# Deferred accumulation of the streamed adaLN weights, with retimed output-projection catch-up and last feature columns of the second FFN

A Trainium2 kernel in Tile, reviewed for correctness before it was run.

## The reference

~~~python
import jax, jax.numpy as jnp
from jax import lax
import numpy as np
D_MODEL = 2048
BATCH = 1
SEQ = 256
DEPTH = 1
N_FOX_HEADS = 8
FOX_HEAD_DIM = D_MODEL // 16
FOX_WIDTH = N_FOX_HEADS * FOX_HEAD_DIM
N_MLSTM_HEADS = 4
MLSTM_V_DIM = D_MODEL // 8
MLSTM_QK_DIM = MLSTM_V_DIM // 2
MLSTM_WIDTH = N_MLSTM_HEADS * MLSTM_V_DIM
MLSTM_QK_WIDTH = N_MLSTM_HEADS * MLSTM_QK_DIM
MIX_WIDTH = FOX_WIDTH + MLSTM_WIDTH
CONV_WIDTH = 4
D_FF = ((8 * D_MODEL // 3 + 255) // 256) * 256
Q_BLOCK = 128
MLSTM_CHUNK = 64
N_ADA = 9
ALPHA = (2 * DEPTH) ** 0.25
BETA = (8 * DEPTH) ** -0.25
LN_EPS = 1e-5
COL_FOX_Q = 0
COL_FOX_K = COL_FOX_Q + FOX_WIDTH
COL_FOX_V = COL_FOX_K + FOX_WIDTH
COL_FOX_F = COL_FOX_V + FOX_WIDTH
COL_MLSTM_Q = COL_FOX_F + N_FOX_HEADS
COL_MLSTM_K = COL_MLSTM_Q + MLSTM_QK_WIDTH
COL_MLSTM_V = COL_MLSTM_K + MLSTM_QK_WIDTH
COL_MLSTM_I = COL_MLSTM_V + MLSTM_WIDTH
COL_MLSTM_F = COL_MLSTM_I + N_MLSTM_HEADS
COL_MLSTM_O = COL_MLSTM_F + N_MLSTM_HEADS
IN_WIDTH = COL_MLSTM_O + MLSTM_WIDTH
kernel_name = 'hymba_fox_mlstm_macaron_deepnorm_adaln'
def _layernorm(x, g=None, b=None):
    xf = x.astype(jnp.float32)
    mu = xf.mean(-1, keepdims=True)
    var = jnp.square(xf - mu).mean(-1, keepdims=True)
    y = (xf - mu) * lax.rsqrt(var + LN_EPS)
    if g is not None:
        y = y * g + b
    return y.astype(x.dtype)
def _modulate(x, shift, scale):
    return _layernorm(x) * (1 + scale) + shift
def _swiglu(h, w_in, w_out):
    gate, up = jnp.split(h @ w_in, 2, axis=-1)
    return (jax.nn.silu(gate) * up) @ w_out
def _fox_attention(q, k, v, log_f):
    B, S = q.shape[:2]
    scale = FOX_HEAD_DIM ** -0.5
    qh = jnp.swapaxes(q, 1, 2)
    kh = jnp.swapaxes(k, 1, 2)
    vh = jnp.swapaxes(v, 1, 2)
    F = jnp.cumsum(jnp.swapaxes(log_f, 1, 2), axis=-1)
    key_pos = jnp.arange(S)
    def block(i):
        start = i * Q_BLOCK
        qb = lax.dynamic_slice_in_dim(qh, start, Q_BLOCK, axis=2)
        Fq = lax.dynamic_slice_in_dim(F, start, Q_BLOCK, axis=2)
        logits = (jnp.einsum('bhqd,bhkd->bhqk', qb, kh).astype(jnp.float32) * scale
                  + Fq[..., :, None] - F[..., None, :])
        q_pos = start + jnp.arange(Q_BLOCK)
        mask = key_pos[None, :] <= q_pos[:, None]
        p = jax.nn.softmax(jnp.where(mask, logits, -jnp.inf), axis=-1).astype(vh.dtype)
        return jnp.einsum('bhqk,bhkd->bhqd', p, vh)
    out = lax.map(block, jnp.arange(S // Q_BLOCK))
    return jnp.transpose(out, (1, 0, 3, 2, 4)).reshape(B, S, FOX_WIDTH)
def _causal_dwconv(u, w, b):
    S = u.shape[1]
    up = jnp.pad(u, ((0, 0), (CONV_WIDTH - 1, 0), (0, 0)))
    return sum(w[j] * up[:, j:j + S] for j in range(CONV_WIDTH)) + b
def _mlstm(q, k, v, i_pre, log_f):
    B, S, H, dk = q.shape
    dv = v.shape[-1]
    L = MLSTM_CHUNK
    nc = S // L
    def chunks4(a):
        return jnp.transpose(a.reshape(B, nc, L, H, a.shape[-1]), (1, 0, 3, 2, 4))
    def chunks3(a):
        return jnp.transpose(a.reshape(B, nc, L, H), (1, 0, 3, 2))
    causal = jnp.tril(jnp.ones((L, L), dtype=bool))
    def step(carry, xs):
        C, n, m = carry
        qc, kc, vc, ic, fc = xs
        b = jnp.cumsum(fc, axis=-1)
        dlog = jnp.where(causal, b[..., :, None] - b[..., None, :] + ic[..., None, :], -jnp.inf)
        m_inter = b + m[..., None]
        m_t = jnp.maximum(m_inter, dlog.max(-1))
        s = jnp.einsum('bhtd,bhsd->bhts', qc, kc).astype(jnp.float32) * jnp.exp(dlog - m_t[..., None])
        inter = jnp.exp(m_inter - m_t)
        num = (inter[..., None] * jnp.einsum('bhtd,bhdv->bhtv', qc, C)
               + jnp.einsum('bhts,bhsv->bhtv', s, vc))
        den = inter * jnp.einsum('bhtd,bhd->bht', qc, n) + s.sum(-1)
        h = num / jnp.maximum(jnp.abs(den), jnp.exp(-m_t))[..., None]
        bL = b[..., -1]
        wlog = bL[..., None] - b + ic
        m_new = jnp.maximum(bL + m, wlog.max(-1))
        decay = jnp.exp(bL + m - m_new)
        wk = kc * jnp.exp(wlog - m_new[..., None])[..., None]
        C_new = decay[..., None, None] * C + jnp.einsum('bhsd,bhsv->bhdv', wk, vc)
        n_new = decay[..., None] * n + wk.sum(2)
        return (C_new, n_new, m_new), h
    init = (jnp.zeros((B, H, dk, dv), jnp.float32),
            jnp.zeros((B, H, dk), jnp.float32),
            jnp.zeros((B, H), jnp.float32))
    xs = (chunks4(q), chunks4(k), chunks4(v), chunks3(i_pre), chunks3(log_f))
    _, h = lax.scan(step, init, xs)
    return jnp.transpose(h, (1, 0, 3, 2, 4)).reshape(B, S, H, dv)
def _token_mixer(h, w_in, fox_f_bias, mlstm_conv_w, mlstm_conv_b, mlstm_i_bias,
                 mlstm_f_bias, mlstm_norm_g, w_out):
    B, S, _ = h.shape
    z = h @ w_in
    fq = z[..., COL_FOX_Q:COL_FOX_K].reshape(B, S, N_FOX_HEADS, FOX_HEAD_DIM)
    fk = z[..., COL_FOX_K:COL_FOX_V].reshape(B, S, N_FOX_HEADS, FOX_HEAD_DIM)
    fv = z[..., COL_FOX_V:COL_FOX_F].reshape(B, S, N_FOX_HEADS, FOX_HEAD_DIM)
    fox_logf = jax.nn.log_sigmoid((z[..., COL_FOX_F:COL_MLSTM_Q] + fox_f_bias).astype(jnp.float32))
    y_fox = _fox_attention(fq, fk, fv, fox_logf)
    qk = jax.nn.silu(_causal_dwconv(z[..., COL_MLSTM_Q:COL_MLSTM_V], mlstm_conv_w, mlstm_conv_b))
    mq = qk[..., :MLSTM_QK_WIDTH].reshape(B, S, N_MLSTM_HEADS, MLSTM_QK_DIM)
    mk = qk[..., MLSTM_QK_WIDTH:].reshape(B, S, N_MLSTM_HEADS, MLSTM_QK_DIM) * (MLSTM_QK_DIM ** -0.5)
    mv = z[..., COL_MLSTM_V:COL_MLSTM_I].reshape(B, S, N_MLSTM_HEADS, MLSTM_V_DIM)
    m_i = (z[..., COL_MLSTM_I:COL_MLSTM_F] + mlstm_i_bias).astype(jnp.float32)
    m_logf = jax.nn.log_sigmoid((z[..., COL_MLSTM_F:COL_MLSTM_O] + mlstm_f_bias).astype(jnp.float32))
    hm = _mlstm(mq, mk, mv, m_i, m_logf)
    hm = hm * lax.rsqrt(jnp.square(hm).mean(-1, keepdims=True) + LN_EPS)
    hm = hm * mlstm_norm_g.reshape(N_MLSTM_HEADS, MLSTM_V_DIM)
    o = jax.nn.sigmoid(z[..., COL_MLSTM_O:IN_WIDTH]).reshape(B, S, N_MLSTM_HEADS, MLSTM_V_DIM)
    y_mlstm = (o * hm).reshape(B, S, MLSTM_WIDTH).astype(h.dtype)
    y = jnp.concatenate([y_fox, y_mlstm], axis=-1)
    return y @ w_out
def _layer(x, c, w_ada, b_ada, ffn1_w_in, ffn1_w_out, ln1_g, ln1_b, w_in, fox_f_bias,
           mlstm_conv_w, mlstm_conv_b, mlstm_i_bias, mlstm_f_bias, mlstm_norm_g, w_out,
           ln2_g, ln2_b, ffn2_w_in, ffn2_w_out, ln3_g, ln3_b):
    ada = (jax.nn.silu(c) @ w_ada + b_ada)[:, None, :]
    sh1, sc1, g1, sh2, sc2, g2, sh3, sc3, g3 = jnp.split(ada, N_ADA, axis=-1)
    h = _swiglu(_modulate(x, sh1, sc1), ffn1_w_in, ffn1_w_out)
    x = _layernorm(ALPHA * x + 0.5 * (1 + g1) * h, ln1_g, ln1_b)
    h = _token_mixer(_modulate(x, sh2, sc2), w_in, fox_f_bias, mlstm_conv_w, mlstm_conv_b,
                     mlstm_i_bias, mlstm_f_bias, mlstm_norm_g, w_out)
    x = _layernorm(ALPHA * x + (1 + g2) * h, ln2_g, ln2_b)
    h = _swiglu(_modulate(x, sh3, sc3), ffn2_w_in, ffn2_w_out)
    x = _layernorm(ALPHA * x + 0.5 * (1 + g3) * h, ln3_g, ln3_b)
    return x
def setup_inputs(seed: int = 0) -> dict:
    key = jax.random.key(seed)
    ks = jax.random.split(key, 24)
    f32 = jnp.float32
    def nrm(k, shape, s):
        return jax.random.normal(k, shape, f32) * s
    D = D_MODEL
    return {
        'x': nrm(ks[0], (BATCH, SEQ, D), 1.0),
        'c': nrm(ks[1], (BATCH, D), 1.0),
        'w_ada': nrm(ks[2], (DEPTH, D, N_ADA * D), 0.1 * D ** -0.5),
        'b_ada': nrm(ks[3], (DEPTH, N_ADA * D), 0.01),
        'ffn1_w_in': nrm(ks[4], (DEPTH, D, 2 * D_FF), D ** -0.5),
        'ffn1_w_out': nrm(ks[5], (DEPTH, D_FF, D), BETA * D_FF ** -0.5),
        'ln1_g': 1.0 + nrm(ks[6], (DEPTH, D), 0.05),
        'ln1_b': nrm(ks[7], (DEPTH, D), 0.02),
        'w_in': nrm(ks[8], (DEPTH, D, IN_WIDTH), D ** -0.5),
        'fox_f_bias': jnp.linspace(1.0, 6.0, N_FOX_HEADS, dtype=f32)[None, :] + nrm(ks[9], (DEPTH, N_FOX_HEADS), 0.1),
        'mlstm_conv_w': nrm(ks[10], (DEPTH, CONV_WIDTH, 2 * MLSTM_QK_WIDTH), CONV_WIDTH ** -0.5),
        'mlstm_conv_b': nrm(ks[11], (DEPTH, 2 * MLSTM_QK_WIDTH), 0.02),
        'mlstm_i_bias': nrm(ks[12], (DEPTH, N_MLSTM_HEADS), 0.1),
        'mlstm_f_bias': jnp.linspace(3.0, 6.0, N_MLSTM_HEADS, dtype=f32)[None, :] + nrm(ks[13], (DEPTH, N_MLSTM_HEADS), 0.1),
        'mlstm_norm_g': 1.0 + nrm(ks[14], (DEPTH, MLSTM_WIDTH), 0.05),
        'w_out': nrm(ks[15], (DEPTH, MIX_WIDTH, D), BETA * MIX_WIDTH ** -0.5),
        'ln2_g': 1.0 + nrm(ks[16], (DEPTH, D), 0.05),
        'ln2_b': nrm(ks[17], (DEPTH, D), 0.02),
        'ffn2_w_in': nrm(ks[18], (DEPTH, D, 2 * D_FF), D ** -0.5),
        'ffn2_w_out': nrm(ks[19], (DEPTH, D_FF, D), BETA * D_FF ** -0.5),
        'ln3_g': 1.0 + nrm(ks[20], (DEPTH, D), 0.05),
        'ln3_b': nrm(ks[21], (DEPTH, D), 0.02),
    }
def reference(x, c, w_ada, b_ada, ffn1_w_in, ffn1_w_out, ln1_g, ln1_b, w_in, fox_f_bias,
              mlstm_conv_w, mlstm_conv_b, mlstm_i_bias, mlstm_f_bias, mlstm_norm_g, w_out,
              ln2_g, ln2_b, ffn2_w_in, ffn2_w_out, ln3_g, ln3_b):
    for l in range(DEPTH):
        x = _layer(x, c, w_ada[l], b_ada[l], ffn1_w_in[l], ffn1_w_out[l], ln1_g[l], ln1_b[l],
                   w_in[l], fox_f_bias[l], mlstm_conv_w[l], mlstm_conv_b[l], mlstm_i_bias[l],
                   mlstm_f_bias[l], mlstm_norm_g[l], w_out[l], ln2_g[l], ln2_b[l],
                   ffn2_w_in[l], ffn2_w_out[l], ln3_g[l], ln3_b[l])
    return x
_drawn_inputs = setup_inputs
def setup_inputs(seed=0):
    import zlib
    import numpy as np
    out = dict(_drawn_inputs(seed))
    spreads = {}
    factors = {'b_ada': 5.098,
     'mlstm_conv_b': 7.331,
     'mlstm_i_bias': 200.0,
     'mlstm_norm_g': 6.076,
     'ln2_b': 2.802,
     'ln3_b': 2.772}
    for name, (base, spread) in spreads.items():
        noise = np.random.default_rng([zlib.crc32(name.encode()), seed]).standard_normal(out[name].shape)
        drawn = base * np.exp(spread * noise) if base else spread * noise
        out[name] = __import__('jax').numpy.asarray(drawn.astype(out[name].dtype))
    for name, factor in factors.items():
        out[name] = (out[name] * factor).astype(out[name].dtype)
    return out
~~~

## The kernel before

This version passed the check below.

Parts that the change does not touch are left out, as marked.

~~~python
from contextlib import ExitStack
import concourse.bass as bass
import concourse.tile as tile
from concourse import mybir
from concourse._compat import with_exitstack
F32 = mybir.dt.float32
F32R = mybir.dt.float32r
AF = mybir.ActivationFunctionType
ALU = mybir.AluOpType
AX = mybir.AxisListType
PSUM = bass.MemoryType.PSUM
P = 128
T = 256
D = 2048
KD = D // P
DFF = 5632
KF = DFF // P
ALPHA = 2.0 ** 0.25
EPS = 1e-5
NFH = 8
NMH = 4
MV = 256
C_FQ, C_FK, C_FV = 0, 1024, 2048
C_MQ, C_MK, C_MV, C_MO = 3080, 3592, 4104, 5136
QK_SCALE = 128.0 ** -0.5
NEG = -1.0e30
class Rows:
    def __init__(self, sizes, tile_of):
        self.parts = []
        for i, n in enumerate(sizes):
            first = sum(sizes[:i])
            self.parts.append((first, first + n, tile_of(i, n)))
    def __getitem__(self, key):
        p, k, t = key
        a, b = (k.start, k.stop) if isinstance(k, slice) else (k, k + 1)
        first, tile_ = next((f, x) for f, e, x in self.parts if f <= a and b <= e)
        return tile_[p, slice(a - first, b - first) if isinstance(k, slice) else k - first, t]
@with_exitstack
def layer_kernel(
# ... lines 40 to 45 left out
):
    nc = tc.nc
    V, S, G_, PE, SP = nc.vector, nc.scalar, nc.gpsimd, nc.tensor, nc.sync
    cst = ctx.enter_context(tc.tile_pool(name="cst", bufs=1))
    wp = ctx.enter_context(tc.tile_pool(name="wp", bufs=1))
    def gap(pool, nbytes, name):
        pool.tile([P, nbytes // 4], F32, tag=name, name=name)
    wp.tile([P, 4, 520], F32, tag="raw", bufs=3, name="raw_place")
    gap(wp, 320, "gap_hi")
    wp.tile([P, 1024], F32R, tag="hi", bufs=6, name="hi_place")
    wp.tile([P, 10], F32, tag="sums", bufs=4, name="sums_place")
    wp.tile([P, 2, 3], F32, tag="nm", bufs=4, name="nm_place")
    wp.tile([P, 1024], F32R, tag="lo", bufs=6, name="lo_place")
    ap = ctx.enter_context(tc.tile_pool(name="ap", bufs=1))
    sm = ctx.enter_context(tc.tile_pool(name="sm", bufs=2))
    pm = ctx.enter_context(tc.tile_pool(name="pm", bufs=5, space=PSUM))
    pa = ctx.enter_context(tc.tile_pool(name="pa", bufs=3, space=PSUM))
    def mm_tile(name):
        return pm.tile([P, 512], F32, tag="mm", name=name)
    def aux_tile(name):
        return pa.tile([P, 512], F32, tag="aux", name=name)
    ident = cst.tile([P, P], F32, name="ident")
# ... lines 68 to 70 left out
    tri = ap.tile([P, 2 * P], F32, tag="ahi", name="tri")
# ... lines 72 to 74 left out
    trir = cst.tile([P, 2 * P], F32R, name="trir")
# ... lines 76 to 78 left out
    crow = ap.tile([KD, P], F32, tag="alo", name="crow")
    SP.dma_start(crow, c[0].rearrange("(k p) -> k p", p=P))
    res = cst.tile([P, 2, D], F32, name="res")
    for a in range(2):
        SP.dma_start(res[:, a, :], x[0, a * P:(a + 1) * P, :])
    csil = cst.tile([P, KD], F32, name="csil")
    cps = aux_tile("cps")
    PE.transpose(cps[:, :KD], crow, ident[:KD, :KD])
    S.activation(csil, cps[:, :KD], AF.Silu)
    bcol = cst.tile([P, 9, KD], F32, name="bcol")
    mhalf = cst.tile([P, 8], F32, name="mhalf")
    G_.memset(mhalf, -0.5)
    def load_bcol():
        brow = ap.tile([72, 2, P], F32, tag="ahi", name="brow")
# ... lines 93 to 99 left out
    gbias = cst.tile([P, 16], F32, name="gbias")
    hcol = cst.tile([P, 8, 6], F32, name="hcol")
    def load_mixer_smalls():
        hrow = ap.tile([6, 1024], F32, tag="acc", name="hrow")
# ... lines 104 to 117 left out
    scsh = cst.tile([P, 9, KD], F32, name="scsh")
    gate = cst.tile([P, D], F32, name="gate")
    def pair_cols(v, j):
        return w_ada[0, :, v * D:(v + 2) * D].rearrange("k (v n) -> k v n", v=2)[:, :, j * 512:(j + 1) * 512]
    def ada_acc(acc, raw, k):
        if k == 0:
            V.tensor_scalar_mul(acc, raw, csil[:, k:k + 1])
        else:
            V.scalar_tensor_tensor(out=acc, in0=raw, scalar=csil[:, k:k + 1], in1=acc,
                                   op0=ALU.mult, op1=ALU.add)
    def ada_split(acc, tag):
        ahi = ap.tile([P, 512], F32R, tag="ahi", name=f"ahi{tag}")
        alo = ap.tile([P, 512], F32R, tag="alo", name=f"alo{tag}")
        split(acc, ahi, alo)
        return ahi, alo
    def ada_sum(parts, tag):
        bc = aux_tile(f"bc{tag}")
        for i in range(2):
            PE.matmul(bc, onesr, parts[i], start=i == 0, stop=i == 1)
        return bc
    def ada_pair(v, js):
        for j in js:
            src = pair_cols(v, j)
            acc = ap.tile([P, 2, 512], F32, tag="acc", name=f"acc{v}_{j}")
            for k in range(KD):
                raw = ap.tile([P, 2, 512], F32, tag="araw", bufs=2, name=f"ar{v}_{j}_{k}")
                SP.dma_start(raw, src[k * P:(k + 1) * P])
                ada_acc(acc, raw, k)
                yield
            for i in range(2):
                parts = ada_split(acc[:, i, :], f"{v}_{j}_{i}")
                for _ in range(2):
                    yield PAUSE
                bc = ada_sum(parts, f"{v}_{j}_{i}")
                dg = ap.tile([P, 4, P], F32, tag="alo", name=f"dg{v}_{j}_{i}")
                V.tensor_tensor(out=dg, in0=bc.rearrange("p (a b) -> p a b", b=P),
                                in1=ident.unsqueeze(1).to_broadcast([P, 4, P]), op=ALU.mult)
                V.tensor_reduce(out=scsh[:, v + i, j * 4:(j + 1) * 4], in_=dg, axis=AX.X, op=ALU.add)
            cs = scsh[:, v:v + 2, j * 4:(j + 1) * 4]
            V.tensor_tensor(out=cs, in0=cs, in1=bcol[:, v:v + 2, j * 4:(j + 1) * 4], op=ALU.add)
    def ada_gate(v, s):
        for j in range(2):
            c0 = v * D + j * 1024
            acc = ap.tile([P, 1024], F32, tag="acc", name=f"acc{v}_{j}")
            for k in range(KD):
                raw = ap.tile([P, 1024], F32, tag="araw", bufs=2, name=f"ar{v}_{j}_{k}")
                SP.dma_start(raw, w_ada[0, k * P:(k + 1) * P, c0:c0 + 1024])
                ada_acc(acc, raw, k)
                yield
            G_.dma_start(gate[:, j * 1024:(j + 1) * 1024], b_ada[0:1, c0:c0 + 1024].to_broadcast([P, 1024]))
            for i in range(2):
                parts = ada_split(acc[:, i * 512:(i + 1) * 512], f"{v}_{j}_{i}")
                for _ in range(2):
                    yield PAUSE
                bc = ada_sum(parts, f"{v}_{j}_{i}")
                gs = gate[:, j * 1024 + i * 512:j * 1024 + (i + 1) * 512]
                V.scalar_tensor_tensor(out=gs, in0=bc, scalar=1.0, in1=gs, op0=ALU.add, op1=ALU.add)
                if s != 1.0:
                    V.tensor_scalar_mul(gs, gs, s)
    ada_left = {}
    PAUSE = 1
    def ada_queue(*parts):
        def gen():
            for p in parts:
                yield from p
                parts_done[0] += 1
                yield PAUSE
        ada_left["g"] = gen()
    parts_done = [0]
    owed = [0]
    def pump(n):
        owed[0] += n
        while owed[0] >= 1:
            if next(ada_left["g"], 0) is PAUSE:
                break
            owed[0] -= 1
    def need(n):
        while parts_done[0] < n and next(ada_left["g"], 0) != 0:
            owed[0] = 0
    def inv_root(dst, vv):
        G_.tensor_tensor(out=dst, in0=vv, in1=mhalf[:, :vv.shape[-1]], op=ALU.pow)
    def together(*gens):
        gens = list(gens)
        while gens:
            gens = [g for g in gens if next(g, 0) is None]
    def row_std(mv, rs, st, tag):
        V.bn_aggr(mv, st)
        yield
        V.tensor_scalar_add(mv[:, 1:2], mv[:, 1:2], EPS)
        yield
        inv_root(rs, mv[:, 1:2])
        yield
    def small(n, tag, name):
        return (wp if tag == "sums" else sm).tile([P, n], F32, tag=tag, bufs=4, name=name)
    def stat_tile(tag):
        return sm.tile([P, 4, 6], F32, tag="st", bufs=6, name=f"st_{tag}")
# ... lines 214 to 217 left out
    def modulate_both(v, j, rs, xT):
        xf = npool.tile([P, 4, T], F32, tag="xf", name=f"xf{ntag()}")
# ... lines 220 to 230 left out
        for q in range(4):
            k = 4 * j + q
            S.activation(xf[:, q, :], tps[q // 2][:, (q % 2) * T:(q % 2 + 1) * T], AF.Identity,
                         bias=scsh[:, v, k:k + 1], scale=scsh[:, v + 1, k:k + 1])
            hi, lo = (x[:, k, :] for x in xT)
            S.copy(hi, xf[:, q, :])
            yield
            V.tensor_tensor(out=lo, in0=xf[:, q, :], in1=hi.bitcast(F32), op=ALU.subtract)
            yield
    def modulate_tile(v, a, k0, nk, rs, xT, xs=None, on_v=False):
        ts_ = slice(a * P, (a + 1) * P)
        n = npool.tile([P, nk * P], F32, tag="n", bufs=2, name=f"n_{ntag()}")
        r = res[:, a, k0 * P:(k0 + nk) * P]
        if on_v:
            V.tensor_scalar(out=n, in0=r, scalar1=rs[:, 0:1], scalar2=rs[:, 1:2], op0=ALU.mult, op1=ALU.add)
        else:
            S.activation(n, r, AF.Identity, bias=rs[:, 1:2], scale=rs[:, 0:1])
        tp = aux_tile(f"tp{ntag()}")
# ... lines 249 to 252 left out
        xf = npool.tile([P, nk, P], F32, tag="xf" if xs is None else "xe", bufs=2 if xs is None else 6,
                        name=f"xf{ntag()}")
        for q in range(nk):
            k = k0 + q
            if q % 2:
                V.tensor_scalar(out=xf[:, q, :], in0=tpv[:, q, :], scalar1=scsh[:, v + 1, k:k + 1],
                                scalar2=scsh[:, v, k:k + 1], op0=ALU.mult, op1=ALU.add)
            else:
                S.activation(xf[:, q, :], tpv[:, q, :], AF.Identity,
                             bias=scsh[:, v, k:k + 1], scale=scsh[:, v + 1, k:k + 1])
            if xs is not None:
                xs[a, k] = xf[:, q, :]
        yield
        hi, lo = (x[:, k0:k0 + nk, ts_] for x in xT)
        S.copy(hi, xf)
        yield V.tensor_tensor(out=lo, in0=xf, in1=hi.bitcast(F32), op=ALU.subtract)
    def new_xT(tag):
        return (xp.tile([P, KD, T], F32R, name=f"xhi_{tag}"), xp.tile([P, KD, T], F32R, name=f"xlo_{tag}"))
    def load_w(src, nk, w, name, place=None):
        raw = wp.tile([P, nk, w], F32, tag="raw", bufs=3, name=f"raw_{name}")
        SP.dma_start(raw, src.rearrange("(k p) n -> p k n", p=P))
        h = nk // 2 if nk * w <= 2048 else nk // 4
        for q in range(nk // h):
            if place:
                for k in range(q * h, q * h + h):
                    hi, lo = place(k)
                    split(raw[:, k, :], hi, lo)
                    yield k, hi, lo
                continue
            hi = wp.tile([P, h, w], F32R, tag="hi", bufs=6, name=f"hi_{name}{q}")
            lo = wp.tile([P, h, w], F32R, tag="lo", bufs=6, name=f"lo_{name}{q}")
            split(raw[:, q * h:(q + 1) * h, :], hi, lo)
            for kk in range(h):
                yield q * h + kk, hi[:, kk, :], lo[:, kk, :]
    def mm3(o, ah, al, bh, bl, start, stop):
        PE.matmul(o, ah, bh, start=start, stop=False)
        PE.matmul(o, ah, bl, start=False, stop=False)
        return PE.matmul(o, al, bh, start=False, stop=stop)
    def cols_form_a(src, c0, outs, xT, name, npump, halves=(0, 1)):
        xhi, xlo = xT
        for kh in halves:
            for k8, hi, lo in load_w(src[kh * 1024:(kh + 1) * 1024, c0:c0 + 256], 8, 256, f"{name}_{kh}"):
                k = kh * 8 + k8
                for f in range(2):
                    fs = slice(f * P, (f + 1) * P)
                    mm3(outs[f], hi[:, fs], lo[:, fs], xhi[:, k, :], xlo[:, k, :],
                        k == 8 * halves[0], k == 8 * halves[-1] + 7)
            npump()
    def ffn_in(w, xT, hT, j0, tag, npump):
        for j in range(j0, DFF // 256):
            ps = [mm_tile(f"gu_{tag}{j}_{f}") for f in range(2)]
            for gu in range(2):
                cols_form_a(w, gu * DFF + j * 256, [p[:, gu * T:(gu + 1) * T] for p in ps], xT,
                            f"{tag}i{j}_{gu}", npump)
            for f in range(2):
                sg = sm.tile([P, T], F32, tag="sg", bufs=2, name=f"sg_{tag}{j}_{f}")
                S.activation(sg, ps[f][:, :T], AF.Silu)
                V.tensor_tensor(out=hT[:, 2 * j + f, :], in0=sg, in1=ps[f][:, T:], op=ALU.mult)
    def out_proj(w, rows, nk, tag, npump, finish, before=None, turn=0, nheld=3, spare=None):
        st = [stat_tile(f"{tag}{a}") for a in range(2)]
        col = 0
        late = []
        def catch_up(n):
            while n and late:
                if next(late[0], 0) == 0:
                    late.pop(0)
                else:
                    n -= 1
        for width in (1024, 512, 512):
            nb, kn = width // 512, 2048 // width
            nu = nk // kn
            ps = {(a, b): mm_tile(f"o_{tag}{col}{a}{b}") for b in range(nb) for a in range(2)}
            lastg = col + width == D
            held, kept, last = [], [], []
            def products(a, args, w=512, k0=turn, k1=(turn - 1) % nk):
# ... lines 328 to 335 left out
            def last_products(a, w=512):
                if a == 0:
                    last.append(products(a, held, w))
                    return
                args = held[:-kn] + kept + held[-kn:]
                with tc.issue_after(last[0].ins):
                    products(a, args, w, args[0][0] if kept and nu == nheld + 1 else None, args[-1][0])
            def add_up(a, ps=ps, col=col, bs=range(nb), w=512):
                for b in bs:
# ... lines 345 to 354 left out
            for i in range(nu):
                u = (i + turn // kn) % nu
                hs = []
                if before:
                    before(u * kn)
                keep = spare and lastg and i == nu - nheld - 1
                place, rows_ = spare() if keep else (None, rows)
                for k in range(u * kn, u * kn + kn, 2):
                    hs += rows_(k)
                for kk, hi, lo in load_w(w[u * kn * P:(u + 1) * kn * P, col:col + width], kn, width,
                                         f"{tag}o{col}_{u}", place):
                    arg = (u * kn + kk, *hs[kk], hi, lo)
                    if keep:
                        products(0, [arg])
                        kept.append(arg)
                    elif lastg and i >= nu - nheld or not lastg and i == nu - 1:
                        held.append(arg)
                    else:
                        for a in range(2):
                            products(a, [arg])
                if not lastg and i == nu - 1:
                    late += [add_up(a, bs=(b,)) for b in range(nb) for a in range(2)]
                    products(0, held)
                    catch_up(2)
                    products(1, held)
                else:
                    catch_up(2)
                if not lastg or i < nu - 4:
                    npump()
            if lastg:
                catch_up(99)
                finish(last_products, add_up, st)
            else:
                col += width
    def ln_params(g, b, tag):
        lg = lnp.tile([P, D], F32, tag="lg", name=f"lg_{tag}")
        lb = lnp.tile([P, D], F32, tag="lb", name=f"lb_{tag}")
        SP.dma_start(lg, g.to_broadcast([P, D]))
        SP.dma_start(lb, b.to_broadcast([P, D]))
        return lg, lb
# ... lines 395 to 428 left out
    def boundary(products, add_up, st, lgb, v, tag, xT, entry, nk):
        mv, rs, sums, mr = ([small(n, t, f"{t}_{tag}{a}") for a in range(2)]
                            for n, t in ((2, "mv"), (1, "rs"), (10, "sums"), (2, "mr")))
        xs = {}
        sq = ap.tile([P, 1024], F32, tag="araw", bufs=2, name=f"sq_{tag}")
        with tc.manual_schedule(engines={mybir.EngineType.DVE}):
            products(0, 256)
            products(1)
            for _ in add_up(0, w=256):
                pass
            together(row_std(mv[0], rs[0], st[0], f"{tag}a0"))
            aff = [ln_affine(a, rs[a], mv[a], lgb, sums[a], sq) for a in range(2)]
            lns = [ln_stats(mr[a], sums[a], f"{tag}m{a}") for a in range(2)]
            for _ in aff[0]:
                pass
            together(lns[0])
            together(lns[0])
            m = [[modulate_tile(v, a, k, 2, mr[a], xT, xs if k < 6 else None, a + k == 0) for k in range(0, 8, 2)]
                 + [modulate_tile(v, a, k, 2, mr[a], xT) for k in range(8, nk, 2)] for a in range(2)]
            m0, m1 = m
            next(m0[0])
            next(m0[1])
            for _ in add_up(1):
                pass
            together(row_std(mv[1], rs[1], st[1], f"{tag}a1"))
            next(m0[0])
# ... lines 455 to 472 left out
            for i in range(3, len(m0)):
# ... lines 474 to 480 left out
                for b in (m0[i], m1[i]):
                    next(entry, None)
                    last = next(b)
        return last, mr, xs
    def to_out(products, add_up, st, lgb):
        mv, rs = ([small(n, t, f"{t}_last{a}") for a in range(2)] for n, t in ((2, "mv"), (1, "rs")))
        with tc.manual_schedule(engines={mybir.EngineType.DVE}):
# ... lines 488 to 497 left out
            for a in range(2):
                for _ in add_up(a, w=256):
                    pass
                together(row_std(mv[a], rs[a], st[a], f"last{a}"))
                for j in range(2):
                    first(a, j)
                if a:
                    second(0, 1536, 2048)
                    second(1, 0, 256)
                    second(1, 256, 512)
                for j in range(a, 3 + a):
                    second(a, j * 512, (j + 1) * 512)
    def cols_1024(raws, xs, split_, load, ps, xT, npump, u0, u1):
        for a in range(2):
            for u, raw in enumerate(raws):
                for q in range(2):
                    k = 2 * u + q
                    for b in range(2):
                        PE.matmul(ps[a, b], xs[a, k], raw(q, b), start=k == 2 * u0, stop=False)
        for u in range(u0 + len(raws), u1):
            for k, hi, lo in split_.get(u) or load(u):
                for a in range(2):
                    ts_ = slice(a * P, (a + 1) * P)
                    for b in range(2):
                        bs = slice(b * 512, (b + 1) * 512)
                        mm3(ps[a, b], xT[0][:, k, ts_], xT[1][:, k, ts_], hi[:, bs], lo[:, bs],
                            k == 2 * u0, k == 2 * u1 - 1)
            npump()
    def entry_of(load, got, u0, u1):
        for u in range(u0, u1):
            got[u] = []
            for item in load(u):
                got[u].append(item)
                yield
    R_F, R_IN, R_OUT, R_MX, R_A, R_B = 1.25, 1.2, 1, 1.42, .9, .6
    NP = 2
    right = dict(side="right")
    def at(rate):
        return lambda: pump(rate)
    hp = tc.alloc_tile_pool(name="hp1", bufs=1)
    hT = Rows([8, 8, 4, KF - 20], lambda i, n: hp.tile([P, n, T], F32, tag=f"hT{i}", name=f"hT1_{i}"))
    h0 = [hp.tile([P, 2, T], F32R, name=f"h0_{i}") for i in range(2)]
    xp = tc.alloc_tile_pool(name="xp1", bufs=1, **right)
    npool = tc.alloc_tile_pool(name="np1", bufs=1, **right)
    xT = new_xT("f1")
    W1 = ffn1_w_in[0]
    def first_ada(j, ws=iter(())):
        src = pair_cols(0, j)
        if j % 2:
            acc = ap.tile([P, 2, 512], F32, tag="acc", name=f"acc0_{j}")
        else:
            acc = gate[:, :1024].rearrange("p (v n) -> p v n", v=2)
        for kk in range(8):
            if kk % 3 == 2:
                raws = []
                for h in range(2):
                    k = 2 * kk + h
                    raw = ap.tile([P, 2, 512], F32, tag="araw", bufs=2, name=f"ar0_{j}_{k}")
                    SP.dma_start(raw, src[k * P:(k + 1) * P])
                    raws.append(raw)
            else:
                raw = wp.tile([P, 2, 2, 512], F32, tag="raw", bufs=3, name=f"ar0_{j}_{kk}")
                for h in range(2):
                    k = 2 * kk + h
                    SP.dma_start(raw[:, h], src[k * P:(k + 1) * P])
                raws = [raw[:, h] for h in range(2)]
            for h in range(2):
                k = 2 * kk + h
                if k < KD - 1:
                    ada_acc(acc, raws[h], k)
                else:
                    for b in range(2):
                        bs = slice(b * 256, (b + 1) * 256)
                        ada_acc(acc[:, :, bs], raws[h][:, :, bs], k)
            if kk == 5:
                mb = modulate_both(0, j, rs0, xT)
            if kk in (5, 6):
                next(mb)
            yield
        cps = aux_tile(f"cp{j}"), mm_tile(f"cq{j}")
        def column(q):
            cp = cps[q % 2][:, q:q + 2]
            for v in range(2):
                PE.matmul(cp[:, v:v + 1], acc[:, v, q * P:(q + 1) * P], ones[:, 0:1], start=True, stop=True)
            k = 4 * j + q
            V.tensor_tensor(out=scsh[:, 0:2, k:k + 1], in0=cp.unsqueeze(2), in1=bcol[:, 0:2, k:k + 1], op=ALU.add)
        column(0)
        next(mb)
        column(1)
        next(mb)
        next(mb)
        column(2)
        next(ws, None)
        next(mb)
        column(3)
        next(mb)
        next(ws, None)
        for _ in mb:
            pass
        yield
    NS = 12
# ... lines 599 to 606 left out
    def first_in(j, i, ws):
# ... lines 608 to 610 left out
        for h in range(2):
            for k, hi, lo in ws:
                for b, ps in enumerate(pss):
                    fs = slice((2 * b + h) * P, (2 * b + h + 1) * P)
                    mm3(ps[:, h * T:(h + 1) * T], hi[:, fs], lo[:, fs], xT[0][:, k, :], xT[1][:, k, :],
                        k == 4 * j, k == 4 * j + 3)
        for b, ps in enumerate(pss):
            f0 = 2 * NS * gu + 4 * q + 2 * b
            part = first_part(f0, f0 + 2).rearrange("p f t -> p (f t)")
            if j == 0:
                S.copy(part, ps)
            else:
                V.tensor_tensor(out=part, in0=part, in1=ps, op=ALU.add)
            if j == 3 and gu:
                for f in range(f0, f0 + 2):
                    sg = sm.tile([P, T], F32, tag="sg", bufs=2, name=f"sgs{f}")
# ... lines 627 to 653 left out
    for j in range(4):
        fa = first_ada(j + 1) if j < 3 else load_mixer_smalls()
        for i in range(NS):
            first_in(j, i, ws if i + j == 0 else first_w(j, i))
            for _ in range(i not in (4, 9, 11)):
                next(fa, 0)
            if j == 3 and i > 2:
                pump(R_F)
    npool.release()
    ffn_in(W1, xT, hT, NS, "f1", at(R_IN))
    xp.release()
    lnp = tc.alloc_tile_pool(name="ln1", bufs=1, **right)
    lgb = ln_params(ln1_g, ln1_b, "1")
    for t in ("hhi", "hlo"):
        lnp.tile([P, 2, T], F32R, tag=t, bufs=6, name=f"{t}_place")
    gap(lnp, 320, "gap_h")
    need(1)
    W = w_in[0]
    def mo_raw(u):
        raw = wp.tile([P, 2, 1024], F32, tag="raw", bufs=3, name=f"raw_mo{u}")
        SP.dma_start(raw, W[u * 256:(u + 1) * 256, C_MO:C_MO + 1024].rearrange("(k p) n -> p k n", p=P))
        return lambda q, b: raw[:, q, b * 512:(b + 1) * 512]
    def mo_load(u):
        for k, hi, lo in load_w(W[u * 256:(u + 1) * 256, C_MO:C_MO + 1024], 2, 1024, f"mo_{u}"):
            yield 2 * u + k, hi, lo
    ent = {}
    def finish1(products, add_up, st):
        need(2)
        hp.release()
        ent["xp"] = tc.alloc_tile_pool(name="xp2", bufs=1)
        gap(ent["xp"], 544, "gap_x")
        ent["np"] = tc.alloc_tile_pool(name="np2", bufs=1)
        ent["f"] = (products, add_up, st)
    def h_rows(k):
        if first:
            hhi, hlo = first.pop()
        else:
            hhi = lnp.tile([P, 2, T], F32R, tag="hhi", bufs=6, name=f"hh{ntag()}")
            hlo = lnp.tile([P, 2, T], F32R, tag="hlo", bufs=6, name=f"hl{ntag()}")
# ... lines 693 to 695 left out
    def spare1():
        ws = [hp.tile([P, 4, 512], F32R, tag=f"hT{i}", name=f"kept{i}") for i in range(2)]
        hs = hp.tile([P, 4, T], F32R, tag="hT2", name="kept2")
        free = [h0, (hs[:, 0:2, :], hs[:, 2:4, :])]
        def rows_(k):
            hi, lo = free.pop(0)
            split(hT[:, k:k + 2, :], hi, lo)
            return [(hi[:, q, :], lo[:, q, :]) for q in range(2)]
        return lambda k: (ws[0][:, k, :], ws[1][:, k, :]), rows_
    out_proj(ffn1_w_out[0], h_rows, KF, "f1", at(R_OUT), finish1, spare=spare1)
    xp, npool = ent["xp"], ent["np"]
    xT = new_xT("mx")
    raws = [mo_raw(u) for u in range(3)]
    mow = {}
    fence, _, xs = boundary(*ent["f"], lgb, 3, "1", xT, entry_of(mo_load, mow, 3, 6), KD)
    lnp.release()
    mps = {(a, b): mm_tile(f"mo{a}{b}") for a in range(2) for b in range(2)}
# ... lines 713 to 716 left out
    mx = tc.alloc_tile_pool(name="mx", bufs=1, **right)
    yF = mx.tile([P, NFH, T], F32, tag="yF", name="yF")
    def m_tile(name, dt=F32):
        return mx.tile([P, 2, MV + 2], dt, tag="m", bufs=9, name=name)
    yM = [m_tile(f"yM{h}") for h in range(NMH)]
    og = [m_tile(f"og{h}") for h in range(NMH)]
    mask2 = mx.tile([P, 2 * P], F32, name="mask2")
# ... lines 724 to 762 left out
    def log_sigmoid(dst, src):
        ab = sm.tile([P, 2, 12], F32, tag="ab", bufs=1, name="ab")
# ... lines 765 to 780 left out
    gz = mx.tile([P, 2, 16], F32, name="gz")
# ... lines 782 to 786 left out
    lg = mx.tile([P, 2, 12], F32, name="lg")
    ccol = mx.tile([P, 2, 12], F32, name="ccol")
    fcol, mcol = ccol[:, :, 0:8], ccol[:, :, 8:12]
    nfrow = [mx.tile([8, T], F32R, name=f"nfrow{i}") for i in range(2)]
    rowsel = mx.tile([8, 8], F32R, name="rowsel")
    V.tensor_copy(rowsel, ident[:8, :8])
    def fox_head(qs, h):
        yield from wait(["gates"])
        lps = aux_tile(f"lps{h}")
        s = mx.tile([P, 3 * P], F32, tag="s", bufs=2, name=f"s{h}")
        nm = wp.tile([P, 2, 3], F32, tag="nm", bufs=4, name=f"nm{h}")
# ... lines 798 to 818 left out
        if h in (2, 3):
            pT = mx.tile([P, 2, T + 4], F32, tag="u", bufs=2, name=f"pT{h}").rearrange("p a t -> p (a t)")
        else:
            pT = mx.tile([P, 3 * P], F32, tag="pT", bufs=2, name=f"pT{h}")
# ... lines 823 to 841 left out
    acol = mx.tile([P, 2, 4], F32, name="acol")
    nacol = mx.tile([P, 2, 4], F32, name="nacol")
    em = mx.tile([P, 2, 4], F32, name="em")
    ng = [mx.tile([4, T], F32R, name=f"ng{i}") for i in range(2)]
    gp = [mx.tile([4, P + T], F32, name=f"gp{i}") for i in range(2)]
# ... lines 847 to 894 left out
    ss = mx.tile([P, 2, NMH], F32, name="ss")
    def hm(h):
        return yM[h][:, :, :MV]
    def mlstm_head(o, h):
# ... lines 899 to 902 left out
        dm = mx.tile([P, T + P], F32, tag="dm", bufs=2, name=f"dm{h}")
# ... lines 904 to 920 left out
        for tt in range(2):
            dn = sm.tile([P, 2], F32, tag="dn", bufs=4, name=f"dn{h}{tt}")
# ... lines 923 to 930 left out
    rr = mx.tile([P, 8], F32, name="rr")
# ... lines 932 to 962 left out
    cols_form_b(C_MV, 512, [256, 264], use_mv, "mv")
    side.append(gates())
    cols_form_b(C_MV, 0, [512], use_mv, "mv")
    def new_qk(name, before):
        until(before)
        return mx.tile([P, 2, T], F32, tag="qk", bufs=4, name=name)
    for j in range(2):
# ... lines 970 to 973 left out
        for i in range(2):
            u = mx.tile([P, 2, T + 4], F32, tag="u", bufs=2, name=f"u_{j}_{i}")
            V.memset(u[:, :, 0:4], 0.0)
            S.copy(u[:, :, 4:], ps[i].rearrange("p (a t) -> p a t", a=2))
            us.append(u)
            os_.append(new_qk(f"o_{2 * j + i}", ()))
        side.append(conv_heads(us, os_, 2 * j))
        side += [mlstm_head(o, 2 * j + i) for i, o in enumerate(os_)]
    side.append(mlstm_rms())
    side += [mlstm_out(h) for h in range(NMH)]
    for j in (2, 3, 0, 1):
        ps = form_a_pair(C_FQ + j * 256, C_FK + j * 256, f"f{j}")
        for i in range(2):
            h = 2 * j + i
            qs = new_qk(f"qs{h}", [f"o{h - 4}" if h >= 4 else f"qs{h + 4}"])
            S.mul(qs[:, 0, :], ps[i][:, :T], QK_SCALE)
            S.copy(qs[:, 1, :], ps[i][:, T:])
            side.append(fox_head(qs, h))
    cols_form_b(C_FV, 0, [512], use_fv, "fv")
    done.add("fv0")
    xp.release()
    lnp = tc.alloc_tile_pool(name="ln2", bufs=1)
    lgb = ln_params(ln2_g, ln2_b, "2")
    def before(k):
        until([f"row{i}" for i in (k, k + 1)])
        if k == 2:
            need(4)
    gap(lnp, 224, "gap_y")
    yhi, ylo = (lnp.tile([P, NFH, T], F32R, name=f"y{i}") for i in ("hi", "lo"))
    def y_rows(k):
        if k >= 8:
            return [m_parts[(k - 8) // 2, b] for b in range(2)]
        hi, lo = yhi[:, k:k + 2, :], ylo[:, k:k + 2, :]
        if f"parts{k}" not in done:
            split(yF[:, k:k + 2, :], hi, lo)
            done.add(f"parts{k}")
        return [(hi[:, q, :], lo[:, q, :]) for q in range(2)]
    W2 = ffn2_w_in[0]
    def gu_raw(u):
        raw = wp.tile([P, 2, 2, 512], F32, tag="raw", bufs=3, name=f"raw_gu{u}")
        src = W2[u * 256:(u + 1) * 256, :].rearrange("k (g n) -> k g n", g=2)[:, :, :512]
        for k in range(2):
            SP.dma_start(raw[:, k], src[k * P:(k + 1) * P])
        return lambda q, b: raw[:, q, b, :]
    def gu_load(u):
        raw = gu_raw(u)
        for k in range(2):
            hi = wp.tile([P, 1024], F32R, tag="hi", bufs=6, name=f"hi_gu{u}{k}")
            lo = wp.tile([P, 1024], F32R, tag="lo", bufs=6, name=f"lo_gu{u}{k}")
            for b in range(2):
                split(raw(k, b), hi[:, b * 512:(b + 1) * 512], lo[:, b * 512:(b + 1) * 512])
            yield 2 * u + k, hi, lo
    def finish2(products, add_up, st):
        mx.release()
        ent["xp"] = tc.alloc_tile_pool(name="xp3", bufs=1, **right)
        ent["np"] = tc.alloc_tile_pool(name="np3", bufs=1, **right)
        ent["f"] = (products, add_up, st)
    def spare2():
        los = [mx.tile([P, 512], F32R, tag="qk", bufs=4, name=f"lo_kept{k}") for k in range(4)]
        his = mx.tile([P, 4, 512], F32R, tag="yF", name="hi_kept")
        return lambda k: (his[:, k, :], los[k]), y_rows
    out_proj(w_out[0], y_rows, KD, "mx", step, finish2, before, 4, 3, spare2)
    xp, npool = ent["xp"], ent["np"]
    xT = new_xT("f2")
    raws = [gu_raw(u) for u in range(3)]
    guw = {}
    fence, mr2, xs = boundary(*ent["f"], lgb, 6, "2", xT, entry_of(gu_load, guw, 3, 4), 8)
    lnp.release()
    gups = {(a, g): mm_tile(f"ge{g}{a}") for a in range(2) for g in range(2)}
    with tc.issue_after(fence.ins):
        cols_1024(raws, xs, guw, gu_load, gups, xT, at(R_A), 0, 4)
    npool.release()
    hp = tc.alloc_tile_pool(name="hp2", bufs=1)
    hT = hp.tile([P, KF, T], F32, name="hT2")
    first.append([hp.tile([P, 2, T], F32R, name=f"h1_{i}") for i in range(2)])
    npool = tc.alloc_tile_pool(name="np4", bufs=1, **right)
# ... lines 1050 to 1052 left out
    for a in range(2):
        for g in range(2):
            S.copy(part(a, g), gups[a, g])
    def half_in(j, kh, tag):
        ps = [mm_tile(f"{tag}{j}_{f}") for f in range(2)]
        for gu in range(2):
            cols_form_a(W2, gu * DFF + j * 256, [p[:, gu * T:(gu + 1) * T] for p in ps], xT,
                        f"{tag}{j}_{gu}", at(R_B if kh else R_A), (kh,))
        return ps
    for j in range(2, 10):
        if j == 8:
            for _ in mb:
                pass
        if j in (7, 9):
            need(5 if j == 7 else 6)
            mb = modulate_both(6, 2 if j == 7 else 3, mr2, xT)
            next(mb)
        ps = half_in(j, 0, "fh")
        for f in range(2):
            i = 2 * j + f
            S.copy(hT[:, i, :], ps[f][:, :T])
            S.copy(hT[:, i + 16, :], ps[f][:, T:])
    for _ in mb:
        pass
    gups = {(a, g): mm_tile(f"gf{g}{a}") for a in range(2) for g in range(2)}
    cols_1024([], {}, {}, gu_load, gups, xT, at(R_B), 4, 8)
    for a in range(2):
        for g in range(2):
            V.tensor_tensor(out=part(a, g), in0=part(a, g), in1=gups[a, g], op=ALU.add)
        S.activation(part(a, 0), part(a, 0), AF.Silu)
        V.tensor_tensor(out=part(a, 0), in0=part(a, 0), in1=part(a, 1), op=ALU.mult)
    for j in range(2, 10):
        ps = half_in(j, 1, "fs")
        if j == 2:
            for a in range(2):
                tp = aux_tile(f"tpe{a}")
                for q in range(4):
                    PE.transpose(tp[:, q * P:(q + 1) * P], part(a, 0)[:, q * P:(q + 1) * P], ident)
                S.copy(hT[:, 0:4, a * P:(a + 1) * P], tp.rearrange("p (k t) -> p k t", k=4))
        for f in range(2):
# ... lines 1093 to 1096 left out
            sg = sm.tile([P, T], F32, tag="sg", bufs=2, name=f"sgf{i}")
            S.activation(sg, g, AF.Silu)
            V.tensor_tensor(out=g, in0=sg, in1=u, op=ALU.mult)
    npool.release()
    ffn_in(W2, xT, hT, 10, "f2", at(R_B))
    need(7)
    xp.release()
    lnp = tc.alloc_tile_pool(name="ln3", bufs=1, **right)
    lgb = ln_params(ln3_g, ln3_b, "3")
    for t in ("hhi", "hlo"):
        lnp.tile([P, 2, T], F32R, tag=t, bufs=6, name=f"{t}_place")
    gap(lnp, 320, "gap_h")
    def finish3(products, add_up, st):
        to_out(products, add_up, st, lgb)
    out_proj(ffn2_w_out[0], h_rows, KF, "f2", at(R_B), finish3)
    hp.release()
    lnp.release()
_INS = ['x', 'c', 'w_ada', 'b_ada', 'ffn1_w_in', 'ffn1_w_out', 'ln1_g', 'ln1_b', 'w_in', 'fox_f_bias',
        'mlstm_conv_w', 'mlstm_conv_b', 'mlstm_i_bias', 'mlstm_f_bias', 'mlstm_norm_g', 'w_out',
        'ln2_g', 'ln2_b', 'ffn2_w_in', 'ffn2_w_out', 'ln3_g', 'ln3_b']
_OUTS = [((1, 256, 2048), 'float32')]
def kernel(**inputs):
# ... lines 1119 to 1125 left out
    for name in _INS:
        a = _np.ascontiguousarray(inputs[name])
        arrays[f"in_{name}_dram"] = a
        args.append(nc.dram_tensor(f"in_{name}_dram", a.shape, _mybir.dt.from_np(a.dtype), kind="ExternalInput").ap())
    for i, (shape, dtype) in enumerate(_OUTS):
        dt = _mybir.dt.from_np(_np.dtype(dtype))
        args.append(nc.dram_tensor(f"out_{i}_dram", shape, dt, kind="ExternalOutput").ap())
# ... lines 1133 to 1137 left out
~~~

## The change

The adaLN weight blocks are streamed in while other phases run. Each block's multiply-add on VectorE is now queued in `landing` and emitted at the next `pump`, so that VectorE does not stop in its queue for a DMA that was only just issued. An extra `PAUSE` after the last block lets the queue empty before the accumulator is split. The mixer's output projection spaces its late `add_up` steps differently for short groups, and the last four feature columns of the second FFN are modulated inside `cols_1024`, just before they are needed.

~~~diff
--- before.py
+++ after.py
@@ -141,10 +141,10 @@
             acc = ap.tile([P, 2, 512], F32, tag="acc", name=f"acc{v}_{j}")
             for k in range(KD):
                 raw = ap.tile([P, 2, 512], F32, tag="araw", bufs=2, name=f"ar{v}_{j}_{k}")
                 SP.dma_start(raw, src[k * P:(k + 1) * P])
-                ada_acc(acc, raw, k)
-                yield
+                landing.append((acc, raw, k))
+                yield PAUSE if k == KD - 1 else None
             for i in range(2):
                 parts = ada_split(acc[:, i, :], f"{v}_{j}_{i}")
                 for _ in range(2):
                     yield PAUSE
@@ -161,10 +161,10 @@
             acc = ap.tile([P, 1024], F32, tag="acc", name=f"acc{v}_{j}")
             for k in range(KD):
                 raw = ap.tile([P, 1024], F32, tag="araw", bufs=2, name=f"ar{v}_{j}_{k}")
                 SP.dma_start(raw, w_ada[0, k * P:(k + 1) * P, c0:c0 + 1024])
-                ada_acc(acc, raw, k)
-                yield
+                landing.append((acc, raw, k))
+                yield PAUSE if k == KD - 1 else None
             G_.dma_start(gate[:, j * 1024:(j + 1) * 1024], b_ada[0:1, c0:c0 + 1024].to_broadcast([P, 1024]))
             for i in range(2):
                 parts = ada_split(acc[:, i * 512:(i + 1) * 512], f"{v}_{j}_{i}")
                 for _ in range(2):
@@ -184,16 +184,22 @@
                 yield PAUSE
         ada_left["g"] = gen()
     parts_done = [0]
     owed = [0]
+    landing = []
+    def add_landed():
+        while landing:
+            ada_acc(*landing.pop(0))
     def pump(n):
+        add_landed()
         owed[0] += n
         while owed[0] >= 1:
             if next(ada_left["g"], 0) is PAUSE:
                 break
             owed[0] -= 1
     def need(n):
         while parts_done[0] < n and next(ada_left["g"], 0) != 0:
+            add_landed()
             owed[0] = 0
     def inv_root(dst, vv):
         G_.tensor_tensor(out=dst, in0=vv, in1=mhalf[:, :vv.shape[-1]], op=ALU.pow)
     def together(*gens):
@@ -376,10 +382,12 @@
                     late += [add_up(a, bs=(b,)) for b in range(nb) for a in range(2)]
                     products(0, held)
                     catch_up(2)
                     products(1, held)
-                else:
+                elif nu > 4:
                     catch_up(2)
+                elif not lastg:
+                    catch_up(3)
                 if not lastg or i < nu - 4:
                     npump()
             if lastg:
                 catch_up(99)
@@ -506,16 +514,18 @@
                     second(1, 0, 256)
                     second(1, 256, 512)
                 for j in range(a, 3 + a):
                     second(a, j * 512, (j + 1) * 512)
-    def cols_1024(raws, xs, split_, load, ps, xT, npump, u0, u1):
+    def cols_1024(raws, xs, split_, load, ps, xT, npump, u0, u1, before=None):
         for a in range(2):
             for u, raw in enumerate(raws):
                 for q in range(2):
                     k = 2 * u + q
                     for b in range(2):
                         PE.matmul(ps[a, b], xs[a, k], raw(q, b), start=k == 2 * u0, stop=False)
         for u in range(u0 + len(raws), u1):
+            if before:
+                before(u)
             for k, hi, lo in split_.get(u) or load(u):
                 for a in range(2):
                     ts_ = slice(a * P, (a + 1) * P)
                     for b in range(2):
@@ -1062,21 +1072,28 @@
     for j in range(2, 10):
         if j == 8:
             for _ in mb:
                 pass
-        if j in (7, 9):
-            need(5 if j == 7 else 6)
-            mb = modulate_both(6, 2 if j == 7 else 3, mr2, xT)
+        if j == 7:
+            need(5)
+            mb = modulate_both(6, 2, mr2, xT)
             next(mb)
         ps = half_in(j, 0, "fh")
         for f in range(2):
             i = 2 * j + f
             S.copy(hT[:, i, :], ps[f][:, :T])
             S.copy(hT[:, i + 16, :], ps[f][:, T:])
-    for _ in mb:
-        pass
+    def last_features(u):
+        if u == 5:
+            need(6)
+            mb.append(modulate_both(6, 3, mr2, xT))
+            next(mb[0])
+        if u == 6:
+            for _ in mb[0]:
+                pass
+    mb = []
     gups = {(a, g): mm_tile(f"gf{g}{a}") for a in range(2) for g in range(2)}
-    cols_1024([], {}, {}, gu_load, gups, xT, at(R_B), 4, 8)
+    cols_1024([], {}, {}, gu_load, gups, xT, at(R_B), 4, 8, last_features)
     for a in range(2):
         for g in range(2):
             V.tensor_tensor(out=part(a, g), in0=part(a, g), in1=gups[a, g], op=ALU.add)
         S.activation(part(a, 0), part(a, 0), AF.Silu)
~~~

## The check

The check is the build for the chip, then a run in the instruction-level simulator with its race detector on. The run must end, and the outputs must be finite and agree with the reference within bounds. The ways it can end:

A. it passes
B. a data race: two accesses to the same memory (SBUF, PSUM or DRAM) that nothing orders, a PSUM bank conflict among them
C. a semaphore race: a wait that different increments can meet, or an increment or clear that is not ordered with a wait and can change what the wait sees
D. deadlock or hang: instructions wait on each other for ever, whether the build finds the cycle, the simulator stops, or the run times out
E. NaN or inf turns up in an output or on the way
F. wrong values: finite, but they differ from the reference by more than the check allows
G. a read of memory that was never written or still holds another tile's data, or an access out of bounds
H. the build refuses the kernel: no space, an operand or instruction that the hardware rules do not allow, or a check of the builder such as low-precision accumulation
I. the chip stops the program with an error

## The review, before the run

**Accumulator order.** `pump` calls `add_landed()` first, and the k = 15 block now yields `PAUSE`. `ada_split` is therefore always traced after the sixteenth add when `pump` drives the generator. `need` calls `next` before `add_landed()`. If it were entered with the generator stopped at that `PAUSE`, the split would read an incomplete `acc`. By the counts below, every `need` up to boundary 2 finds its part already done, so this hole stays shut there.

**Bursts on `araw` (bufs=2).** A `PAUSE` does not decrement `owed`, so the pump after five or six pauses issues several blocks at once. Their adds are traced later. Ordinarily that is safe: the third DMA waits for a slot, and the first block's add depends only on its own DMA and `acc`, so the scheduler can issue it.

**The other user of `araw`.** `boundary` takes `sq = ap.tile([P, 1024], F32, tag="araw", bufs=2, ...)`. If two blocks are still in `landing` on entry, both slots are held by tiles whose last reader is not yet traced.

Pump counts, where a stretch of 16 blocks now costs 15 units (k = 15 is free):
- First FFN: 9 × 1.25 + 40 × 1.2 = 59.25.
- `ffn1_w_out`: 22 + 11 + 7 = 40 pumps at 1, giving 99.25. Its last pump issues one block. At boundary 1 one slot is pending and `sq` gets the other: safe.
- Mixer at 1.42: `cols_1024` 5, four `cols_form_b` × 4, six `form_a_pair` × 4, and output-projection groups of 8 and 4. That is 57 pumps if each hidden `step` pumps once. The last group never pumps, because `i < nu - 4` is `i < 0`.

The total goes from 178.77 to 180.19 on the last pump, so that pump issues two blocks, k = 13 and k = 14 of the twelfth stretch. `finish2` calls neither `need` nor `pump`, so boundary 2 starts with `landing` holding two entries.

Their adds are traced at the next `pump`, which sits in `with tc.issue_after(fence.ins): cols_1024(raws, xs, guw, ...)`. `fence` is the `V.tensor_tensor(out=lo, ...)` that ends the boundary, a VectorE instruction. Each VectorE instruction traced in that block must be issued after it.

The cycle is then:
- `sq`'s first write waits for an `araw` slot;
- the slot waits for `ada_acc` of k = 13;
- that add must follow `fence`;
- `fence` follows the statistics in `sums`, computed by `ln_affine(..., sq)`.

In the old code the add was traced together with its DMA, before the boundary, so no such cycle existed. The doubt is the pump count in hidden lines. 56 would leave one pending block and pass; 55 or 57 leaves two.

**Checked and found safe.**
- Catch-up: for `nu == 4`, `catch_up(3)` or nothing now runs in place of the old `else` branch's `catch_up(2)`, and `catch_up(99)` still empties `late` before `finish`. The delayed evacuations do not depend on the matmuls waiting for `mm` banks.
- `gate` is rewritten only after the boundary's `add_up` has read it: by the counts above, the next `ada_gate` has not reached its `gate` DMA at either boundary.
- `last_features`: u = 4, 5 use k = 8..11, and u = 6 first drains `mb[0]`, which fills k = 12..15. `mb = []` is bound before `cols_1024` runs, and the earlier `mb` is drained at j = 8. `need(6)` precedes the `scsh` reads.
- Numerics: the adds keep their order k = 0..15.

**Least trusted place:** `landing` carried across `boundary(..., "2", ...)` while `sq` shares `araw`.

Chances: A 27%, B 2%, C 1%, D 55%, E 1%, F 8%, G 3%, H 3%, I 0%.

Forecast: D

## The result

The version deadlocked.

~~~text
DeadlockException: Deadlock detected!
Tile raw_gu3_12625 (needed by I-12626, InstDMACopy from kernel.py::1026) is waiting for a slot of tag 'raw' of pool 'wp' (bufs=3); all of that tag's slots are held by raw_gu0_12359, raw_gu1_12362, raw_gu2_12365.
Tile sq_2_12376 (needed by I-12511, InstActivation from kernel.py::416) is waiting for a slot of tag 'araw' of pool 'ap' (bufs=2); all of that tag's slots are held by ar6_3_13_12282, ar6_3_14_12284.
If the tiles on a line above must be live at the same time, raise bufs= for their tag or give some of them another tag.
  line 1150, in kernel: with _tile.TileContext(nc) as tc:
~~~

## The repair

A later version passed the same check. Against the failing version:

~~~diff
--- before.py
+++ after.py
@@ -186,19 +186,19 @@
     parts_done = [0]
     owed = [0]
     landing = []
     def add_landed():
         while landing:
             ada_acc(*landing.pop(0))
     def pump(n):
         add_landed()
         owed[0] += n
-        while owed[0] >= 1:
+        while owed[0] >= 1 and len(landing) < 2:
             if next(ada_left["g"], 0) is PAUSE:
                 break
             owed[0] -= 1
     def need(n):
         while parts_done[0] < n and next(ada_left["g"], 0) != 0:
             add_landed()
             owed[0] = 0
     def inv_root(dst, vv):
         G_.tensor_tensor(out=dst, in0=vv, in1=mhalf[:, :vv.shape[-1]], op=ALU.pow)
@@ -385,18 +385,19 @@
                     products(1, held)
                 elif nu > 4:
                     catch_up(2)
                 elif not lastg:
                     catch_up(3)
                 if not lastg or i < nu - 4:
                     npump()
             if lastg:
                 catch_up(99)
+                add_landed()
                 finish(last_products, add_up, st)
             else:
                 col += width
     def ln_params(g, b, tag):
         lg = lnp.tile([P, D], F32, tag="lg", name=f"lg_{tag}")
         lb = lnp.tile([P, D], F32, tag="lb", name=f"lb_{tag}")
         SP.dma_start(lg, g.to_broadcast([P, D]))
         SP.dma_start(lb, b.to_broadcast([P, D]))
         return lg, lb
~~~

## Which parts matter

Each of these was run through the same check:

- only the part of the repair at lines 195 to 195 (from `while owed[0] >= 1:`) of the failing version: deadlocked ("DeadlockException: Deadlock detected! / Tile raw_mo_3_8370 (needed by I-8371, InstDMACopy from kernel.py::279) is waiting for a slot of tag 'raw' of pool 'wp' (bufs=3); all of that tag's slots are held by raw_mo0_8107, raw_mo1_8109, raw_mo2_8111. / Tile sq_1_8121 (needed by I-8256, InstActivation from kernel.py::416) is waiting for a slot of tag 'araw' of pool 'ap' (bufs=2); all of that tag's slots are held by ar6_0_4_8010, ar6_0_5_8012.")
- only the part of the repair at lines 394 to 394 (from `finish(last_products, add_up, st)`) of the failing version: passed the check

## Why

The change splits each adaLN step in two. The DMA into an `araw` tile is traced at once, while its multiply-add waits in `landing` until `add_landed()` runs, at the start of the next `pump` or inside `need`. A tile's slot cannot be released before its last reader, and that reader may now be traced much later than the DMA.

The tag `araw` (bufs=2) has another user. `boundary` takes `sq = ap.tile([P, 1024], F32, tag="araw", bufs=2, name=f"sq_{tag}")`.

**Arithmetic.** A stretch of 16 blocks costs 15 units, because the k = 15 block yields `PAUSE`. The first FFN gives 59.25 units and `ffn1_w_out` 40. The mixer gives 57 pumps at 1.42, if each hidden `step` pumps once. The last pump of the mixer's output projection moves the total from 178.77 to 180.19, so it issues units 179 and 180: k = 13 and k = 14 of the twelfth stretch. The message names `ar6_3_13_12282` and `ar6_3_14_12284`, which fits. The last group of that projection never pumps (`i < nu - 4` with nu = 4), and `finish2` neither pumps nor calls `need`.

**Code order.**
- The two `araw` tiles are loaded first.
- `raw_gu0` to `raw_gu2` follow.
- Then `boundary` traces the first write of `sq_2`, an activation.
- The entry generator in the boundary traces `raw_gu3`.
- Last comes `cols_1024`, inside `with tc.issue_after(fence.ins):`. Its first `npump()` traces the two adds.

**Cycle.** `sq_2` waits for an `araw` slot, and both slots wait for adds traced later. Those adds are VectorE instructions and must be issued after `fence`, the final VectorE subtraction of the boundary. That subtraction depends on the modulated tiles, hence on `mr`, which is made by `ln_stats` from `sums`; `sums` goes to `ln_affine` together with `sq`. The bodies of those two are left out, so that last link is read from the arguments. Nothing on the cycle can start.

The `raw_gu3` line is a consequence. Its three holders are released by matmuls in `cols_1024` that need `xs`, which the stuck boundary produces.

**The repair.** The line that cures it is `add_landed()` before `finish(last_products, add_up, st)`. Every pending add is then traced ahead of the boundary and of `fence`. Each needs its DMA, `acc` and `csil`, none of which waits for the boundary, so the slots come free. That line alone passed the check. It removes the cycle itself and does not merely hide it from the checker.

The guard `len(landing) < 2` is neither needed nor enough. Alone it deadlocked earlier, at `sq_1`, with `ar6_0_4` and `ar6_0_5` holding the slots. It caps a pump at two new blocks, so the units saved up over the pauses are paid off two per pump. By the review's count the unguarded version reached boundary 1 with one pending block. With the guard, a backlog left two pending there.

The `catch_up` retiming and `last_features` are not faults of their own, since the passing run of `add_landed()` alone kept both.

**Not settled.** The lines after boundary 1 that would hold its fence are left out, so the exact edge that closes the cycle at `sq_1` is not visible. It is also not shown whether `manual_schedule` would have held the adds back without `issue_after`. What the early `add_landed()` costs in VectorE time was not measured.

## On a chip

No program reaches the chip, because the build itself raises `DeadlockException` when it allocates slots. The cycle is not a checker's formality: by the tool message, the code order and the order that `issue_after` imposes, `sq_2` has no free slot until work that must follow it has run.

## The review in hindsight

The review was right in letter and in cause. The deciding step was to look for the other user of `araw` and then count what `landing` holds on entry to each boundary: "k = 13 and k = 14 of the twelfth stretch". The tool names exactly the tiles `ar6_3_13` and `ar6_3_14`.

It then followed the pending adds to where they are traced, inside `with tc.issue_after(fence.ins)`, and closed the cycle through `sums`. Its finding of one pending block at boundary 1 agrees with the failure being at `sq_2` and not at `sq_1`.

The count rested on each hidden `step` pumping once. The review said so and gave the outcome for 55 and 56 pumps as well. It found no fault in `last_features` or in the `catch_up` change, and the partial run bears that out.

## What to carry to other kernels

When a change traces a tile's last reader later than its load, list every other user of that tag and check what is still pending when each of them first writes. Flush the deferred work before any block whose later instructions are ordered behind a fence, because an instruction ordered behind the fence cannot free a slot that the fence's own inputs need. A cap on pending items equal to `bufs` does not by itself prevent this, since it still lets every slot be held. Changing the pacing can also bring the deadlock up elsewhere, as the guard alone deadlocked at `sq_1`, one boundary earlier.
